# A change to a kernel

A Trainium2 kernel in Tile. Each change is traced through the code before it is run; then its result is given, and at the end why.

## The inputs

From the reference program:

~~~python
D_MODEL = 2048
BATCH = 1
SEQ = 256
DEPTH = 2
HEAD_DIM = 128
GRID_W = 64
NA_HEADS = 8
NA_WIDTH = NA_HEADS * HEAD_DIM
NA_WIN_R = 8
NA_WIN_C = 16
WA_HEADS = 8
WA_KV_HEADS = 2
WA_WIDTH = WA_HEADS * HEAD_DIM
WA_KV_WIDTH = WA_KV_HEADS * HEAD_DIM
WA_WINDOW = 128
WA_BLOCK = 128
MIX_WIDTH = NA_WIDTH + WA_WIDTH
PROJ_SPLITS = (NA_WIDTH, NA_WIDTH, NA_WIDTH, WA_WIDTH, WA_KV_WIDTH, WA_KV_WIDTH)
PROJ_WIDTH = sum(PROJ_SPLITS)
D_FF = 5632
CONV_W = 3
ROPE_THETA = 10000.0
EPS = 1e-6
NEG = -1e30
kernel_name = "hybrid_na_swa_convffn_encoder"
_drawn_inputs = setup_inputs
def setup_inputs(seed: int = 0) -> dict:
    key = jax.random.key(seed)
    ks = jax.random.split(key, 20)
    f32 = jnp.float32
    nrm = lambda k, shp, sc: jax.random.normal(k, shp, f32) * sc
    centre = jnp.zeros((CONV_W, 1), f32).at[CONV_W // 2].set(1.0)
    return {
        "x": nrm(ks[0], (BATCH, SEQ, D_MODEL), 1.0),
        "positions": jnp.arange(SEQ, dtype=jnp.int32),
        "ln1_g": 1.0 + nrm(ks[1], (DEPTH, D_MODEL), 0.02),
        "w_in": nrm(ks[2], (DEPTH, D_MODEL, PROJ_WIDTH), D_MODEL ** -0.5),
        "qn_a": 1.0 + nrm(ks[3], (DEPTH, HEAD_DIM), 0.02),
        "kn_a": 1.0 + nrm(ks[4], (DEPTH, HEAD_DIM), 0.02),
        "rpb": nrm(ks[5], (DEPTH, NA_HEADS, 2 * NA_WIN_R - 1, 2 * NA_WIN_C - 1), 0.1),
        "qn_b": 1.0 + nrm(ks[6], (DEPTH, HEAD_DIM), 0.02),
        "kn_b": 1.0 + nrm(ks[7], (DEPTH, HEAD_DIM), 0.02),
        "sink": nrm(ks[8], (DEPTH, WA_HEADS), 0.5),
        "on_a": 1.0 + nrm(ks[9], (DEPTH, NA_WIDTH), 0.02),
        "on_b": 1.0 + nrm(ks[10], (DEPTH, WA_WIDTH), 0.02),
        "w_out": nrm(ks[11], (DEPTH, MIX_WIDTH, D_MODEL), 0.5 * MIX_WIDTH ** -0.5),
        "ln2_g": 1.0 + nrm(ks[12], (DEPTH, D_MODEL), 0.02),
        "w_up": nrm(ks[13], (DEPTH, D_MODEL, 2 * D_FF), D_MODEL ** -0.5),
        "conv_w": centre[None] + nrm(ks[14], (DEPTH, CONV_W, 2 * D_FF), 0.3),
        "conv_b": nrm(ks[15], (DEPTH, 2 * D_FF), 0.01),
        "w_down": nrm(ks[16], (DEPTH, D_FF, D_MODEL), 0.5 * D_FF ** -0.5),
    }
def setup_inputs(seed=0):
    import zlib
    import numpy as np
    out = dict(_drawn_inputs(seed))
    spreads = {}
    factors = {'ln1_g': 2.709,
     'qn_a': 8.0,
     'kn_a': 8.0,
     'qn_b': 7.474,
     'kn_b': 7.626,
     'sink': 8.0,
     'on_a': 5.636,
     'on_b': 5.418,
     'ln2_g': 4.459,
     'conv_b': 8.0}
    for name, (base, spread) in spreads.items():
        noise = np.random.default_rng([zlib.crc32(name.encode()), seed]).standard_normal(out[name].shape)
        drawn = base * np.exp(spread * noise) if base else spread * noise
        out[name] = __import__('jax').numpy.asarray(drawn.astype(out[name].dtype))
    for name, factor in factors.items():
        out[name] = (out[name] * factor).astype(out[name].dtype)
    return out
~~~

## The kernel

This version passes the check below. Parts that the changes do not touch are left out, as marked.

~~~python
import math
from contextlib import ExitStack
import numpy as np
import concourse.bass as bass
import concourse.tile as tile
from concourse import mybir
from concourse._compat import with_exitstack
from concourse.masks import make_identity
F32 = mybir.dt.float32
F32R = mybir.dt.float32r
I32 = mybir.dt.int32
AF = mybir.ActivationFunctionType
ALU = mybir.AluOpType
AX = mybir.AxisListType
P = 128
L = 2
T = 256
TT = T // P
D = 2048
KD = D // P
HD = 128
NH = 8
GRID_W = 64
WIN_R = 8
WIN_C = 16
WINDOW = 128
FF = 5632
NF = FF // P
FG = 4
CHUNKS = (8, 8, 8, 8, 12)
PART = 8
PAIRS = PART // 2
MIDS = 17
NB = 4
EPS = 1e-6
NEG = -1e30
JOBS = ("va0", "kvb", "qb0", "qb1", "ka0", "qa0", "qa1", "ka1", "va1")
NJ = len(JOBS)
KW = T // 2 + WIN_C // 2 * (T // GRID_W)
SCALE = 1.0 / math.sqrt(HD)
LOAD_AHEAD = 3
SPLIT_AHEAD = 4
AHEAD_PRIO = 40
SHIFT = 48
UP_AT = 56
WARM = 14
SPARE = 3 * (("qT", 3),)
@with_exitstack
def encoder_kernel(
    ctx: ExitStack,
# ... lines 51 to 53 left out
):
    nc = tc.nc
    const = ctx.enter_context(tc.tile_pool(name="const", bufs=1))
    wp = ctx.enter_context(tc.tile_pool(name="wp", bufs=2))
    act = ctx.enter_context(tc.tile_pool(name="act", bufs=1))
    work = ctx.enter_context(tc.tile_pool(name="work", bufs=2))
    psum = ctx.enter_context(tc.tile_pool(name="psum", bufs=4, space=bass.MemoryType.PSUM))
    def load_const(name, shape, src, dt=F32):
        t = const.tile(shape, dt, name=name)
        nc.sync.dma_start(out=t, in_=src)
        return t
    x = const.tile([P, TT, D], F32, name="x")
    const.tile([P, SHIFT], F32, name="shift")
    head = const.tile([P, 2 * L * KD + 2 * T], F32, name="head")
    ln_g = head[:, 0:2 * L * KD].rearrange("p (w l k) -> p w l k", w=2, l=L)
    ident = const.tile([P, P], F32, name="ident")
    make_identity(nc, ident)
    ones = const.tile([P, P], F32, name="ones")
    nc.vector.memset(ones, 1.0)
    power = const.tile([P, TT * 4], F32, name="power")
    nc.vector.memset(power, -0.5)
    halfpi = const.tile([P, 1], F32, name="halfpi")
    nc.vector.memset(halfpi, math.pi / 2)
    def mm(ps, lhsT, rhs, start, stop):
        nc.tensor.matmul(ps, lhsT, rhs, start=start, stop=stop, skip_group_check=True)
    def rsqrt(ps, inv_n, dst, tag):
        v = work.tile(list(dst.shape), F32, name="v_" + tag, bufs=1)
        nc.vector.tensor_scalar(v, ps, inv_n, EPS, op0=ALU.mult, op1=ALU.add)
        e = power[:, 0:math.prod(dst.shape[1:])]
        if len(dst.shape) == 3:
            e = e.rearrange("p (t h) -> p t h", t=TT)
        nc.gpsimd.tensor_tensor(dst, v, e, op=ALU.pow)
    def split(hi, lo, src, scale=None):
        if scale is None:
            high = nc.scalar.activation(hi, src, AF.Copy)
            nc.vector.tensor_sub(lo, src, hi.bitcast(F32))
        else:
            high = nc.scalar.activation(hi, src, AF.Copy, scale=scale)
            nc.vector.scalar_tensor_tensor(lo, src, scale, hi.bitcast(F32),
                                           op0=ALU.mult, op1=ALU.subtract)
        return high
    def add_square(acc, src, first):
        sq = acc if first else work.tile([P, T], F32, name="sq", bufs=2)
        nc.scalar.activation(sq, src, AF.Square)
        if not first:
            nc.gpsimd.tensor_add(acc, acc, sq)
    xs = {}
    st = {}
    def prep_x(l, which, k, src):
        xs[k] = act.tile([P, 2, T], F32R, name=f"xs{k}")
        split(xs[k][:, 0], xs[k][:, 1], src, ln_g[:, which, l, k:k + 1])
    def square_x(nb):
        if nb == 0:
            st["ss"] = act.tile([P, TT, NB + 24], F32, name="ss_x")[:, :, 0:NB]
        for tt in range(TT):
            sq = work.tile([P, TT, T], F32, name="prob", bufs=2)
            nc.scalar.activation(sq.rearrange("p t n -> p (t n)"), x[:, tt, nb * 512:(nb + 1) * 512], AF.Square,
                                 accum_out=st["ss"][:, tt, nb:nb + 1])
    def turn_x(l, which, nb):
        for k in range(4 * nb, 4 * nb + 4, 2):
            ps = psum.tile([P, 2, T], F32, name="S", bufs=2)
            for j in range(2):
                for tt in range(TT):
                    nc.tensor.transpose(ps[:, j, tt * P:(tt + 1) * P], x[:, tt, (k + j) * P:(k + j + 1) * P], ident)
            for j in range(2):
                prep_x(l, which, k + j, ps[:, j, :])
    def stat_x(which):
        v = work.tile([P, TT], F32, name="ssum", bufs=2)
        nc.vector.reduce_sum(v, st["ss"], axis=AX.X)
        st["r1"] = act.tile([P, TT], F32, name="r1")
        rsqrt(v, 1.0 / D, st["r1"], "c2")
        if which == 1:
            d = work.tile([P, 4, HD], F32, name="tq", bufs=2)
            for tt in range(TT):
                nc.vector.tensor_scalar(d[:, tt], ident, st["r1"][:, tt:tt + 1], None, op0=ALU.mult)
            ps = psum.tile([P, T], F32, name="pv", bufs=1)
            mm(ps, ones, d[:, 0:TT].rearrange("p t d -> p (t d)"), True, True)
            st["r2"] = act.tile([P, T], F32, name="acc_b")
            nc.scalar.activation(st["r2"], ps, AF.Copy)
    def stat_o(grp):
        ps = psum.tile([P, TT], F32, name="pv", bufs=1)
        for tt in range(TT):
            mm(ps[:, tt:tt + 1], acc_o[grp][:, tt * P:(tt + 1) * P], ones[:, 0:1], True, True)
        st["ro"] = act.tile([P, TT], F32, name="ro", bufs=2)
        rsqrt(ps, 1.0 / (NH * HD), st["ro"], "c2")
    rope = {}
    def rope_base():
        W = [P, TT, HD // 2]
        posf = const.tile([P, TT], F32, name="posf")
        nc.vector.tensor_copy(posf, par["pos"])
        tmp = work.tile([P, 4, HD], F32, name="tq", bufs=2)
# ... lines 145 to 151 left out
        for _ in range(8):
# ... lines 153 to 157 left out
        def nearest(dst, src, unit):
            magic = 1.5 * 2.0 ** 23 * unit
            nc.vector.tensor_scalar(dst, src, i2p, magic, op0=ALU.mult, op1=ALU.add)
            nc.vector.tensor_scalar(dst, dst, magic, None, op0=ALU.subtract)
        def less(dst, k, c):
            nc.vector.scalar_tensor_tensor(dst, k, -c, dst, op0=ALU.mult, op1=ALU.add)
# ... lines 164 to 179 left out
        sin = const.tile(W, F32, name="sin")
        cos = const.tile(W, F32, name="cos")
        nc.scalar.activation(k2, r, AF.Abs)
        nc.scalar.activation(sin, r, AF.Sin)
        nc.scalar.activation(cos, k2, AF.Sin, scale=-1.0, bias=halfpi)
        rope["sin"], rope["cos"] = sin, cos
    def load_qk_g(l):
        par["qk_g"] = act.tile([P, 4, HD], F32, name="qk_g")
        nc.sync.dma_start(out=par["qk_g"], in_=a["qk_g"][l].partition_broadcast(P))
    def rope_tables(l):
        h = HD // 2
        for n, w, s in (("q", 2, SCALE), ("k", 3, 1.0)):
            ta = act.tile([P, TT, HD], F32, name=f"ta_{n}")
            tb = act.tile([P, TT, HD], F32, name=f"tb_{n}")
            for tt in range(TT):
                g1, g2 = par["qk_g"][:, w, 0:h], par["qk_g"][:, w, h:HD]
                for dst, tr, g, sg in ((ta[:, tt, 0:h], "cos", g1, s), (ta[:, tt, h:HD], "cos", g2, s),
                                       (tb[:, tt, 0:h], "sin", g2, -s), (tb[:, tt, h:HD], "sin", g1, s)):
                    nc.vector.scalar_tensor_tensor(dst, rope[tr][:, tt], sg, g, op0=ALU.mult, op1=ALU.mult)
            rope[n] = ta, tb
        gq = act.tile([P, HD], F32, name="gq")
        nc.vector.tensor_scalar(gq, par["qk_g"][:, 0], SCALE, None, op0=ALU.mult)
        rope["ga"] = gq, par["qk_g"][:, 1]
    qT, kT, V, acc_o = {}, {}, {}, {}
    os = {}
    def evac_v(ps, cols, key):
        n = len(range(*cols.indices(512)))
        if key[0] == "b":
            V[key] = act.tile([P, 2, TT, n], F32R, name="v_b", bufs=1)
            for tt in range(TT):
                split(V[key][:, 0, tt], V[key][:, 1, tt], ps[:, tt, cols], st["r1"][:, tt:tt + 1])
            return
        v = act.tile([P, TT, n], F32, name="v_a", bufs=1)
        for tt in range(TT):
            nc.scalar.activation(v[:, tt, :], ps[:, tt, cols], AF.Copy, scale=st["r1"][:, tt:tt + 1])
        V[key] = v
    def evac_qk(ps, nh, kind):
# ... lines 217 to 219 left out
        ss = work.tile([P, TT, 4], F32, name="ss", bufs=2)
        for tt in range(TT):
            q = work.tile([P, 4, HD], F32, name="qtok", bufs=3)[:, :nh, :]
            nc.scalar.activation(q, ps[:, tt, :n].rearrange("p (h d) -> p h d", h=nh), AF.Copy,
                                 scale=st["r1"][:, tt:tt + 1])
            sq = work.tile([P, 4, HD], F32, name="tq", bufs=2)[:, :nh, :]
# ... lines 226 to 228 left out
        if nh < 4:
            ssv = work.tile([P, TT, nh], F32, name="ssk", bufs=1)
            nc.vector.tensor_copy(ssv, ss[:, :, :nh])
            ss = ssv
        r = work.tile([P, TT, nh], F32, name=f"r_qk{nh}", bufs=2)
        rsqrt(ss, 1.0 / HD, r, f"qk{nh}")
        for tt in range(TT):
# ... lines 236 to 240 left out
            else:
                ta, tb = rope["q" if isq else "k"]
                h = HD // 2
                t = work.tile([P, 4, HD], F32, name="tq", bufs=2)[:, :nh, :]
# ... lines 245 to 247 left out
                nc.vector.tensor_add(q, q, t)
        return qn
    def transpose_qk(qn, nh, store, base, bufs, tag, two_parts):
        for p in range(0, nh, 2):
            ps = psum.tile([P, 2, T], F32, name="tr", bufs=1)
# ... lines 253 to 255 left out
            if two_parts:
                t = [act.tile([P, 2, T], F32R, name=n, bufs=k) for n, k in ((tag, bufs), ("mid", MIDS))]
                split(*t, ps)
                for j in range(2):
                    store[base + p + j] = [w[:, j, :] for w in t]
            else:
                t = act.tile([P, 2, T], F32, name=tag, bufs=bufs)
                nc.scalar.activation(t, ps, AF.Copy)
                for j in range(2):
                    store[base + p + j] = t[:, j, :]
    sm = {}
    def load_bias(l, h):
        b = work.tile([P, TT, KW], F32, name="bias", bufs=2)
        nc.sync.dma_start(out=b, in_=a["bias"][l, h])
        sm["bias", h] = b
    def thrice(ps, w, mv, first, last):
        for i, (p, m) in enumerate(((0, 0), (1, 0), (0, 1))):
            mm(ps, w[p], mv[m], first and i == 0, last and i == 2)
    def scores(l, grp, h):
        q = qT[grp, h]
        k = kT[grp, h if grp == "a" else h // 4]
        ps = psum.tile([P, TT, T], F32, name="S", bufs=2)
        if grp == "a":
            p = prob_a[h % len(prob_a)]
            b = sm.pop(("bias", h))
            keys = [slice(tt * (T - KW), tt * (T - KW) + KW) for tt in range(TT)]
            init = 3e38
        else:
            p = work.tile([P, TT, T], F32, name="prob", bufs=2)
            b = par["mask_b"]
            keys = [slice(0, T)] * TT
            init = par["nsink"][:, l * NH + h:l * NH + h + 1]
        n = keys[0].stop
# ... lines 289 to 293 left out
        nm = work.tile([P, TT], F32, name="nm", bufs=3)
        rs = work.tile([P, TT], F32, name="rs", bufs=3)
# ... lines 296 to 301 left out
        if grp == "b":
            es = work.tile([P, TT], F32, name="es", bufs=2)
# ... lines 304 to 309 left out
    def transpose_p(grp, h):
        p = sm.pop((grp, h))
        ps = psum.tile([P, TT, T], F32, name="tr", bufs=1)
# ... lines 313 to 315 left out
        if grp == "a":
            t = work.tile([P, TT, T], F32, name="pT", bufs=4)
# ... lines 318 to 320 left out
        else:
            t = [work.tile([P, TT, T], F32R, name="pT", bufs=4) for _ in range(2)]
            split(*t, ps)
        sm["T", grp, h] = t
    def values(l, grp, h):
        t = sm.pop(("T", grp, h))
        ps = psum.tile([P, T], F32, name="pv", bufs=1)
        if grp == "a":
# ... lines 329 to 336 left out
        if h == 0:
            acc_o[grp] = act.tile([P, T], F32, name=f"acc_{grp}")
        k = g * NH + h
        os[k] = act.tile([P, 2, T], F32R, name="mid", bufs=MIDS)
        split(os[k][:, 0], os[k][:, 1], ps, par["on_g"][:, l, g, h:h + 1])
        add_square(acc_o[grp], ps, h == 0)
    quanta = []
    side = {}
    def at(q, f, *args, half=1):
        side.setdefault((q, half), []).append((f, args))
    def two(ps, w_h, w_l, mv, first, last):
        mm(ps, w_h, mv, first, False)
        mm(ps[:, 1], w_l, mv[:, 0], False, last)
    def three(ps, terms, hv, lv, first, last, apart=False):
        n = len(terms)
        order = [(x_part, w, tt) for x_part, w in ((0, hv), (1, hv), (0, lv)) for tt in range(TT)]
        if apart:
            order.sort(key=lambda o: o[2])
        for x_part, w, tt in order:
            for i, x2 in enumerate(terms):
                mm(ps[:, tt], x2[:, x_part, tt * P:(tt + 1) * P], w[:, i],
                   first and w is hv and x_part == 0 and i == 0, last and w is lv and i == n - 1)
    cur = {}
    def banks(key, first):
        if first:
            cur[key] = psum.tile([P, TT, 512], F32, name="mm", bufs=2)
        return cur[key]
    def q_win(l, j, u):
        def body(q, half, hi, lo):
            ps = banks("in", u == 0 and half == 0)
            hv, lv = (w.rearrange("p (k n) -> p k n", k=2) for w in (hi, lo))
            k = 4 * u + 2 * half
            three(ps, (xs[k], xs[k + 1]), hv, lv, k == 0, k == KD - 2)
            if half == 0:
                return
            if u == 0 and j == 0 and l > 0:
                load_qk_g(l)
            if u == 2 and j == 1:
                rope_tables(l)
            if u == 3:
                if l == 0 and j == 0:
                    at(q + 4, done_win, q, l, j, ps, half=0)
                else:
                    done_win(q, l, j, ps)
        return body
    def done_win(q, l, j, ps):
        name = JOBS[j]
        if name == "kvb":
            evac_v(ps, slice(256, 512), ("b", 0))
            qn = evac_qk(ps, 2, "kb")
            at(q + 5, transpose_qk, qn, 2, _Keyed(kT, "b"), 0, 1, "kTb", True)
        elif name[0] == "v":
            g = int(name[2])
            evac_v(ps, slice(0, 512), ("a", g))
        else:
            g = int(name[2])
            grp = name[1]
            qn = evac_qk(ps, 4, name[:2])
            at(q + 3, transpose_qk, qn, 4, _Keyed(qT if name[0] == "q" else kT, grp), 4 * g,
               3 if name[0] == "q" else 2, name[0] + "T", grp == "b")
            if name in ("qb0", "qb1", "qa0", "ka1"):
# ... lines 398 to 405 left out
    def add_x(nb, ps, r=None):
        xv = x[:, :, nb * 512:(nb + 1) * 512]
        if r is None and not isinstance(ps, _Both):
            nc.vector.tensor_add(xv, xv, ps)
        elif r is None:
            for tt in range(TT):
                nc.vector.tensor_add(xv[:, tt], xv[:, tt], ps[:, tt])
        else:
            for tt in range(TT):
                nc.vector.scalar_tensor_tensor(xv[:, tt], ps[:, tt], r[:, tt:tt + 1], xv[:, tt],
                                               op0=ALU.mult, op1=ALU.add)
    def q_wout(l, grp, nb, u):
        def body(q, half, hi, lo):
            g = 0 if grp == "a" else 1
            ps = banks("out", u == 0 and half == 0)
            hv, lv = (w.rearrange("p (k n) -> p k n", k=2) for w in (hi, lo))
            h = 4 * u + 2 * half
            three(ps, (os[g * NH + h], os[g * NH + h + 1]), hv, lv, h == 0, h == NH - 2)
            if nb == 0 and u == 0 and half == 1:
                stat_o(grp)
            if u == 1 and half == 1:
                if grp == "b":
                    add_x(nb, ps, st["ro"])
                else:
                    whole_x(q, l, 1, nb, ps, st["ro"])
        return body
    def whole_x(q, l, which, nb, ps, r=None, after=(1, 0)):
        with tc.high_priority(offset=4 * AHEAD_PRIO if nb == NB - 1 else 0):
            add_x(nb, ps, r)
        at(q + after[0], square_x, nb, half=after[1])
        at(q + after[0], turn_x, l, which, nb, half=after[1])
        if nb == NB - 1:
            at(q + 1, stat_x, which)
    gs = {}
    count = {}
    def middle(l, f):
        name, bufs = "mid", MIDS
        if f >= NF - CHUNKS[-1]:
            k = count[l] = count.get(l, 0) + 1
            if k > MIDS:
                name, bufs = SPARE[k - MIDS - 1]
        return act.tile([P, 2, T], F32R, name=name, bufs=bufs)
    def q_up(l, f, u):
        def body(q, half, hi, lo):
            if u == 0 and half == 0:
                cur["up"] = psum.tile([P, 2, 2, T], F32, name="mm", bufs=2)
            ps = cur["up"]
            hv, lv = (w.rearrange("p (k j n) -> p k j n", k=4, j=2) for w in (hi, lo))
            for j in range(2):
                for kk in range(4):
                    k = 8 * u + 4 * half + kk
                    two(ps[:, j], hv[:, kk, j], lv[:, kk, j], xs[k], k == 0, k == KD - 1)
            if u == 1 and half == 1:
                glu(l, f, ps)
        return body
    def glu(l, f, ps):
        ux = halo[f % 2]
        r = T // GRID_W
        t = work.tile([P, 2, T], F32, name="prob", bufs=2)
        nc.scalar.activation(t, ps[:, :, 0], AF.Copy)
        nc.vector.tensor_add(t, t, ps[:, :, 1])
        nc.vector.tensor_mul(ux[:, :, r:r + T], t, st["r2"][:, None, :].to_broadcast([P, 2, T]))
        nc.gpsimd.tensor_copy(ux[:, :, 1:r], ux[:, :, T:T + r - 1])
        nc.gpsimd.tensor_copy(ux[:, :, T + r:T + 2 * r - 1], ux[:, :, r + 1:2 * r])
        y = work.tile([P, 2, T], F32, name="pT", bufs=4)
        for j in range(2):
            c = j * NF + f
            w0, w1, w2, b = (par["conv"][:, l, i, c:c + 1] for i in range(4))
            nc.scalar.activation(y[:, j, :], ux[:, j, r:r + T], AF.Identity, scale=w1, bias=b)
            for w, o in ((w0, 0), (w2, 2 * r)):
                nc.vector.scalar_tensor_tensor(y[:, j, :], ux[:, j, o:o + T], w, y[:, j, :],
                                               op0=ALU.mult, op1=ALU.add)
        nc.scalar.activation(t[:, 0, :], y[:, 0, :], AF.Silu)
        m = work.tile([P, T], F32, name="bias", bufs=2)
        nc.vector.tensor_mul(m, t[:, 0, :], y[:, 1, :])
        gs[f] = middle(l, f)
        split(gs[f][:, 0], gs[f][:, 1], m)
        ms[f] = m
        if f % 2 and f < NF - CHUNKS[-1] + PART:
            sums_mid(l, f // 2, ms.pop(f - 1), ms.pop(f))
    ms, ss = {}, {}
    def sums_mid(l, p, m1, m2):
        a, b = slice(0, P), slice(P, T)
        v = work.tile([P, 4, HD], F32, name="tq", bufs=2)
        nc.vector.tensor_add(v[:, 0], m1[:, b], m2[:, b])
        nc.vector.tensor_sub(v[:, 1], v[:, 0], m1[:, a])
        nc.vector.tensor_sub(v[:, 2], m1[:, a], m1[:, b])
        nc.vector.tensor_sub(v[:, 3], m2[:, a], v[:, 1])
        for i in range(2):
            t = middle(l, 2 * p)
            split(t[:, 0], t[:, 1], v[:, 2 * i:2 * i + 2].rearrange("p j n -> p (j n)"))
            for j in range(2):
                ss[p, 2 * i + j] = t[:, :, j * P:(j + 1) * P]
    def q_seven(l, c, i):
        f = sum(CHUNKS[:c]) + 2 * i
        p = f // 2
        a, b = slice(0, P), slice(P, T)
        def body(q, part, hi, lo):
            if i == 0 and part == 0:
                t = psum.tile([P, 2, 512], F32, name="mm", bufs=2)
                ps = {1: t[:, 0], 6: t[:, 1]}
                for n, name, k in ((5, "S", 2), (7, "S", 2), (3, "tr", 1), (4, "pv", 1)):
                    ps[n] = psum.tile([P, 512], F32, name=name, bufs=k)
                cur["seven"] = ps
            ps = cur["seven"]
            hv, lv = (w.rearrange("p (k n) -> p k n", k=2) for w in (hi, lo))
            todo = (((3, ss[p, 3]), (1, gs[f][:, :, a])),
                    ((7, ss[p, 2]), (5, ss[p, 0])),
                    ((4, gs[f + 1][:, :, b]), (6, ss[p, 1])))[part]
            for j, (n, x2) in enumerate(todo):
                for x_part, w in ((0, hv), (1, hv), (0, lv)):
                    mm(ps[n], x2[:, x_part], w[:, j], i == 0 and x_part == 0 and w is hv,
                       i == PAIRS - 1 and w is lv)
            if i == PAIRS - 1 and part == 2:
                with tc.high_priority(offset=AHEAD_PRIO):
                    add_seven(ps)
        return body
    def add_seven(ps):
        t = work.tile([P, 4, HD], F32, name="tq", bufs=2).rearrange("p a d -> p (a d)")
        x11, x12 = x[:, 0, 0:512], x[:, 0, 512:1024]
        x21, x_2, x2_ = x[:, 1, 0:512], x[:, :, 512:1024], x[:, 1, 0:1024].rearrange("p (j n) -> p j n", j=2)
        both = lambda v: v[:, None, :].to_broadcast([P, 2, 512])
        nc.vector.tensor_add(x11, x11, ps[1])
        nc.scalar.activation(t, ps[1], AF.Copy)
        nc.vector.tensor_add(t, t, ps[6])
        nc.vector.tensor_add(x12, x12, t)
        nc.vector.tensor_add(x12, x12, ps[3])
        nc.vector.tensor_add(x_2, x_2, both(ps[5]))
        nc.vector.tensor_add(t, t, ps[7])
        nc.vector.tensor_add(x2_, x2_, both(t))
        nc.vector.tensor_sub(x21, x21, ps[4])
    def leave_x(q, l, nb, after):
        if l + 1 < L:
            at(q + after[0], square_x, nb, half=after[1])
            at(q + after[0], turn_x, l + 1, 0, nb, half=after[1])
            if nb == NB - 1:
                at(q + after[0], stat_x, 0)
        else:
            m = slice(nb * 512, (nb + 1) * 512)
            for tt in range(TT):
                nc.sync.dma_start(out=out[:, tt, m], in_=x[:, tt, m])
    def q_plain(l, c):
        f0 = sum(CHUNKS[:c])
        def body(q, half, hi, lo):
            if half == 0:
                cur["dn"] = psum.tile([P, TT, 512], F32, name="mm", bufs=2)
            ps = cur["dn"][:, 0]
            hv, lv = (w.rearrange("p (k n) -> p k n", k=2) for w in (hi, lo))
            for x_part, w in ((0, hv), (1, hv), (0, lv)):
                for i in range(2):
                    mm(ps, gs[f0 + 4 * half + 2 * i + 1][:, x_part, 0:P], w[:, i],
                       half == 0 and i == 0 and x_part == 0 and w is hv, half == 1 and i == 1 and w is lv)
            if half == 1:
                xv = x[:, 0, 0:512]
                nc.vector.tensor_add(xv, xv, ps)
        return body
    def q_down(l, c, nb, g):
        f0, nf, i0 = sum(CHUNKS[:c]), CHUNKS[c], FG * g
        def body(q, half, hi, lo):
            if nb >= 2:
                if nf > PART and i0 == 0 and half == 0:
                    cur["dn"] = psum.tile([P, TT, 512], F32, name="mm", bufs=2)
                ps = cur["dn"]
            elif half == 0:
                ps = cur["dn", nb] = (psum.tile([P, TT, 512], F32, name="mm", bufs=2) if nb == 0 else
                                      _Both(*(psum.tile([P, 512], F32, name=n, bufs=1) for n in ("tr", "pv"))))
            else:
                ps = cur["dn", nb]
            hv, lv = (w.rearrange("p (k n) -> p k n", k=2) for w in (hi, lo))
            i = i0 + 2 * half
            last = l == L - 1 and c == len(CHUNKS) - 1 and nb == NB - 1
            cut = nf - FG if last or nb < 2 else 0
            if last and i >= cut:
                if i == cut:
                    add_x(nb, ps)
                    cur["end"] = [psum.tile([P, 512], F32, name="S", bufs=2) for _ in range(TT)]
                ps = _Both(*cur["end"])
            three(ps, (gs[f0 + i], gs[f0 + i + 1]), hv, lv, i in (0, cut), i in (cut - 2, nf - 2),
                  last and i == nf - 2)
            if i < nf - 2:
                return
            if last:
                for tt in range(TT):
                    xv = x[:, tt, nb * 512:(nb + 1) * 512]
                    nc.vector.tensor_add(xv, xv, ps[:, tt])
                    for j in range(2):
                        m = slice(nb * 512 + j * 256, nb * 512 + (j + 1) * 256)
                        (nc.sync, nc.scalar)[j].dma_start(out=out[:, tt, m], in_=x[:, tt, m])
                return
            with tc.high_priority(offset=4 * AHEAD_PRIO if c == len(CHUNKS) - 1 and nb == NB - 1 else 0):
                add_x(nb, ps)
            if c == len(CHUNKS) - 1:
                leave_x(q, l, nb, ((3, 0), (1, 1), (5, 0), (1, 1))[nb])
        return body
    for l in range(L):
        for j in range(NJ):
            for u in range(4):
                quanta.append((a["w_in"][l, j, u], q_win(l, j, u), ""))
        for grp in "ba":
            for nb in range(NB):
                for u in range(2):
                    quanta.append((a["w_out"][l, 0 if grp == "a" else 1, nb, u], q_wout(l, grp, nb, u), ""))
        f = 0
        for c, nf in enumerate(CHUNKS):
            up = lambda f: [(a["w_up"][l, f, u], q_up(l, f, u), "up") for u in range(2)]
            down = lambda nb, g: [(a["w_down"][l, sum(CHUNKS[:c]) // FG + g, nb], q_down(l, c, nb, g), "")]
            seven = lambda i: [(a["w_seven"][l, c, i], q_seven(l, c, i), "seven")]
            end = sum(CHUNKS[:c]) + PART + 1
            while f < end:
                quanta += up(f)
                f += 1
            quanta.append((a["w_plain"][l, c], q_plain(l, c), ""))
            if nf == PART:
                for i in range(PAIRS):
                    quanta += seven(i) + down(2 + i // 2, i % 2)
            else:
                for i in range(PAIRS):
                    quanta += seven(i)
                    if f < NF:
                        quanta += up(f)
                        f += 1
                for nb, g in ((2, 0), (2, 1), (2, 2), (0, 2), (3, 0), (1, 2), (3, 1), (3, 2)):
                    quanta += down(nb, g)
    steps = [(q, h) for q in range(len(quanta)) for h in range(3 if quanta[q][2] == "seven" else 2)]
    raw, hl, left, loads, highs = {}, {}, {}, {}, {}
    def load(q, parts=1):
        if q < len(quanta):
            raw[q] = wp.tile([P, 2048], F32, name="raw", bufs=3)
            left[q] = 3 if quanta[q][2] == "seven" else 2
            m = 2048 // parts
            for j in range(parts):
                loads[q] = nc.sync.dma_start(out=raw[q][:, j * m:(j + 1) * m], in_=quanta[q][0][:, j * m:(j + 1) * m])
    def split_seven(w, part, hi, lo):
        hv, lv = (t.rearrange("p (k n) -> p k n", k=2) for t in (hi, lo))
        if part == 1:
            nc.vector.tensor_sub(w[:, 1:3], w[:, 1:3], w[:, 2:4])
            nc.vector.tensor_add(w[:, 3], w[:, 3], w[:, 1])
            nc.vector.tensor_sub(w[:, 0], w[:, 3], w[:, 0])
        return split(hv, lv, (w[:, 1::2], w[:, 1:3], w[:, 0::3])[part])
    def split_w(s, parts=1):
        if s < len(steps):
            q, half = steps[s]
            kind = quanta[q][2]
            o = UP_AT if kind == "up" else 0
            hl[s] = tuple(wp.tile([P, 1024 + 64], F32R, name=t, bufs=SPLIT_AHEAD + 1)[:, o:o + 1024]
                          for t in ("whi", "wlo"))
            with tc.high_priority(offset=AHEAD_PRIO if s >= KD // 2 else 0):
                if kind == "seven":
                    highs[s] = split_seven(raw[q].rearrange("p (k n) -> p k n", k=4), half, *hl[s])
                else:
                    m = 1024 // parts
                    for j in range(parts):
                        highs[s] = split(*(t[:, j * m:(j + 1) * m] for t in hl[s]),
                                         raw[q][:, half * 1024 + j * m:half * 1024 + (j + 1) * m])
            left[q] -= 1
            if left[q] == 0:
                del raw[q]
                load(q + LOAD_AHEAD)
    xT = []
    nc.scalar.dma_start(out=head, in_=a["head"])
    for i in range(KD // 2):
        if i == 0:
            xT.append(head[:, 2 * L * KD:].rearrange("p (j t) -> p j t", j=2))
            continue
        xT.append(act.tile([P, 2, T], F32, name="mid", bufs=MIDS))
        if i < 3:
            nc.scalar.dma_start(out=xT[i], in_=a["xT"][:, 2 * i:2 * i + 2, :])
        if i == 1:
            nc.scalar.activation(const.tile([P, 1], F32, name="junk"), halfpi, AF.Copy)
    def first_x(i):
        for j in range(2):
            prep_x(0, 0, 2 * i + j, xT[i][:, j, :])
    load(0, 4)
    load(1)
    for i in range(3, KD // 2):
        nc.sync.dma_start(out=xT[i], in_=a["xT"][:, 2 * i:2 * i + 2, :])
        if i == 5:
            load(2)
    par = {}
    def load_x(nb):
        n = slice(nb * 512, (nb + 1) * 512)
        with tc.issue_after(loads[LOAD_AHEAD + nb].ins):
            nc.sync.dma_start(out=x[:, :, n], in_=a["x"][:, :, n])
    def square_first(nb):
        with tc.issue_after(highs[2 * (LOAD_AHEAD + nb) + 1].ins):
            square_x(nb)
    def load_rest():
        with tc.issue_after(loads[LOAD_AHEAD + NB].ins):
            load_small()
    def load_small():
        par["mask_b"] = xT[0]
        nc.sync.dma_start(out=par["mask_b"], in_=a["mask_b"])
        for n, shape, src in (
                ("sink", [P, L * NH], a["sink"].partition_broadcast(P)),
                ("on_g", [P, L, 2, NH], a["on_g"]),
                ("conv", [P, L, 4, 2 * NF], a["conv"])):
            par[n] = load_const(n, shape, src)
        par["nsink"] = const.tile([P, L * NH], F32, name="nsink")
        nc.vector.tensor_scalar(par["nsink"], par["sink"], -1.0, None, op0=ALU.mult)
    prob_a = []
    halo = []
    for i in range(2):
        halo.append(const.tile([P, 2, T + 2 * T // GRID_W], F32, name=f"halo{i}"))
        nc.gpsimd.memset(halo[i], 0.0)
    for i in range(3):
        prob_a.append(const.tile([P, TT, T], F32, name=f"prob_a{i}"))
        nc.gpsimd.memset(prob_a[i], 0.0)
    ps = psum.tile([P, T], F32, name="pv", bufs=1)
    for i in range(WARM):
        mm(ps[:, 0:P], ones, ones, True, True)
    for i in range(SPLIT_AHEAD):
        first_x(i)
        split_w(i, 2 if i == 0 else 1)
    for n, shape, dt, src in (
            ("pos", [P, TT], I32, a["pos"]),
            ("inv", [P, HD // 2], F32, a["inv"].partition_broadcast(P))):
        par[n] = load_const(n, shape, src, dt)
    load_qk_g(0)
    for nb in range(NB):
        at(1 + nb, load_x, nb, half=0)
        at(3 + nb, square_first, nb, half=0)
    at(7, stat_x, 0, half=0)
# ... lines 728 to 731 left out
    for s, (q, half) in enumerate(steps):
# ... lines 733 to 739 left out
    def __init__(self, *tiles):
        self.tiles = tiles
    def __getitem__(self, i):
        return self.tiles[i[1]][i[0]]
class _Keyed:
    def __init__(self, d, k):
        self.d, self.k = d, k
    def __setitem__(self, i, v):
        self.d[self.k, i] = v
def _layout(inputs):
# ... lines 750 to 753 left out
    down = np.arange(T).reshape(rows, GRID_W).T.reshape(-1)
# ... lines 755 to 761 left out
    o["head"] = c(np.concatenate([ln_g.reshape(P, -1), o["xT"][:, :2].reshape(P, -1)], 1))
    o["qk_g"] = c(np.stack([f["qn_a"], f["kn_a"], f["qn_b"], f["kn_b"]], 1))
    o["sink"] = c(f["sink"].reshape(-1))
    o["on_g"] = c(np.stack([f["on_a"], f["on_b"]], 1).reshape(L, 2, NH, P).transpose(3, 0, 1, 2))
    conv = np.concatenate([f["conv_w"], f["conv_b"][:, None]], 1)
    o["conv"] = c(conv.reshape(L, 4, 2 * NF, P).transpose(3, 0, 1, 2))
    w = f["w_in"]
    qa, ka, va, qb = (w[:, :, i * 1024:(i + 1) * 1024] for i in range(4))
    kvb = w[:, :, 4096:]
    h = slice(0, 512), slice(512, 1024)
    js = {"kvb": kvb, "qb0": qb[..., h[0]], "qb1": qb[..., h[1]], "va0": va[..., h[0]], "va1": va[..., h[1]],
          "ka0": ka[..., h[0]], "ka1": ka[..., h[1]], "qa0": qa[..., h[0]], "qa1": qa[..., h[1]]}
    wi = np.stack([js[j] for j in JOBS], 1)
    o["w_in"] = c(wi.reshape(L, NJ, 4, 4, P, 512).transpose(0, 1, 2, 4, 3, 5)).reshape(L, NJ, 4, P, 2048)
    o["w_out"] = c(f["w_out"].reshape(L, 2, 2, 4, P, NB, 512).transpose(0, 1, 5, 2, 4, 3, 6)).reshape(
        L, 2, NB, 2, P, 2048)
    o["w_up"] = c(f["w_up"].reshape(L, 2, 8, P, 2, NF, P).transpose(0, 5, 1, 3, 2, 4, 6)).reshape(
        L, NF, 2, P, 2048)
    wd = f["w_down"]
    n = NF // PART
    four = wd[:, :n * PART * P, :1024].reshape(L, n, PART // 2, 2, P, 2, 512)
    o["w_seven"] = c(np.stack([four[:, :, :, k, :, m] for k, m in ((1, 0), (1, 1), (0, 1), (0, 0))], 4)).reshape(
        L, n, PART // 2, P, 2048)
    o["w_plain"] = c(four[:, :, :, 1, :, 0].transpose(0, 1, 3, 2, 4)).reshape(L, n, P, 2048)
    o["w_down"] = c(f["w_down"].reshape(L, NF // FG, FG, P, NB, 512).transpose(0, 1, 4, 3, 2, 5)).reshape(
        L, NF // FG, NB, P, 2048)
    r, cc = np.arange(T) // GRID_W, np.arange(T) % GRID_W
    wr = min(WIN_R, rows)
    r0 = np.clip(r - wr // 2, 0, rows - wr)
    c0 = np.clip(cc - WIN_C // 2, 0, GRID_W - WIN_C)
    inside = ((cc[None] >= c0[:, None]) & (cc[None] < c0[:, None] + WIN_C)
              & (r[None] >= r0[:, None]) & (r[None] < r0[:, None] + wr))
    dr = np.clip(r[None] - r[:, None], -(WIN_R - 1), WIN_R - 1) + WIN_R - 1
    dc = np.clip(cc[None] - cc[:, None], -(WIN_C - 1), WIN_C - 1) + WIN_C - 1
    bias = np.full((L, NH, T, T), NEG, np.float32)
    bias[:, :, inside] = f["rpb"][:, :, dr[inside], dc[inside]]
    bias = bias[:, :, down][:, :, :, down]
    bias = np.stack([bias[:, :, tt * P:(tt + 1) * P, tt * (T - KW):tt * (T - KW) + KW] for tt in range(TT)], 2)
    o["bias"] = c(bias.transpose(0, 1, 3, 2, 4))
    i = np.arange(T)
    mb = np.where(np.abs(i[:, None] - i[None]) <= WINDOW, np.float32(0), np.float32(NEG))
    mb = mb[down][:, down]
    o["mask_b"] = c(mb.reshape(TT, P, T).transpose(1, 0, 2).astype(np.float32))
    return o
def kernel(**inputs):
# ... lines 807 to 811 left out
    for name, arr in _layout(inputs).items():
        arrays[f"in_{name}"] = arr
        args[name] = nc.dram_tensor(f"in_{name}", arr.shape, mybir.dt.from_np(arr.dtype),
                                    kind="ExternalInput").ap()
    out = nc.dram_tensor("out_0", (P, TT, D), F32, kind="ExternalOutput").ap()
# ... lines 817 to 822 left out
~~~

## The check

Each version is built for the chip and then run in the instruction-level simulator with its race detector on. The run must end, and the outputs must be finite and agree with the reference within bounds. A version can fail by a data race, a semaphore race, a deadlock, NaN or inf, wrong values, a read of memory that it has not written, or a refusal by the build. The simulator fills memory that was never written with NaN and refuses most reads of bytes that still belong to an earlier tile. Tile gives a tile its slot at its first write; tiles of one tag take their slots in the order in which the code first writes them, while other ready work may be reordered; a deadlock over slots is found when the kernel is built. The race detector takes semaphore waits and drains, with what follows from them, as order. Queue order serves between TensorE's matmuls and transposes, except in the row-tile case below; on another engine it does not order a compute instruction's write after an earlier compute instruction's read, whatever the distance. It also counts as data races, when nothing orders them, two engines on one PSUM bank and 32-partition quadrant, reads included; two matmuls from different row tiles of one tiling mode into one bank and quadrant; and two Pool instructions in which different Q7 cores both read or both write the same 16 partitions, the cores being counted from each operand's start partition. A wait on an engine's compute instruction covers its earlier compute instructions. Most reads of SBUF or PSUM bytes last written under another tensor's name are refused, padding included.

## Change 1, to the kernel above

~~~diff
--- before.py
+++ after.py
@@ -30,6 +30,7 @@
 CHUNKS = (8, 8, 8, 8, 12)
 PART = 8
 PAIRS = PART // 2
+WHOLE = (0, 2)
 MIDS = 17
 NB = 4
 EPS = 1e-6
@@ -44,7 +45,8 @@
 SHIFT = 48
 UP_AT = 56
 WARM = 14
-SPARE = 3 * (("qT", 3),)
+MIDDLE = MIDS * (("mid", MIDS, 1),) + 3 * (("qT", 3, 1),) + 2 * (("kT", 2, 1),) + (
+    ("kTb", 1, 1), ("v_a", 1, 2), ("v_b", 1, 2))
 @with_exitstack
 def encoder_kernel(
     ctx: ExitStack,
@@ -264,6 +266,14 @@
                 for j in range(2):
                     store[base + p + j] = t[:, j, :]
     sm = {}
+    prob_a = []
+    def tile_a(n):
+        t = act.tile([P, 2 * (T + 32)], F32, name="prob_a", bufs=3)[:, 0:2 * n].rearrange("p (t n) -> p t n", t=2)
+        nc.gpsimd.memset(t, 0.0)
+        return t
+    def load_conv(l):
+        par["conv"] = act.tile([P, 4, 2 * NF], F32, name="conv")
+        nc.sync.dma_start(out=par["conv"], in_=a["conv"][:, l])
     def load_bias(l, h):
         b = work.tile([P, TT, KW], F32, name="bias", bufs=2)
         nc.sync.dma_start(out=b, in_=a["bias"][l, h])
@@ -341,6 +351,7 @@
         split(os[k][:, 0], os[k][:, 1], ps, par["on_g"][:, l, g, h:h + 1])
         add_square(acc_o[grp], ps, h == 0)
     quanta = []
+    late = set()
     side = {}
     def at(q, f, *args, half=1):
         side.setdefault((q, half), []).append((f, args))
@@ -373,6 +384,9 @@
                 load_qk_g(l)
             if u == 2 and j == 1:
                 rope_tables(l)
+            if u == 0 and j == 2:
+                prob_a[:] = [tile_a(T) for _ in range(3)]
+                load_conv(l)
             if u == 3:
                 if l == 0 and j == 0:
                     at(q + 4, done_win, q, l, j, ps, half=0)
@@ -438,17 +452,22 @@
             at(q + 1, stat_x, which)
     gs = {}
     count = {}
-    def middle(l, f):
-        name, bufs = "mid", MIDS
-        if f >= NF - CHUNKS[-1]:
-            k = count[l] = count.get(l, 0) + 1
-            if k > MIDS:
-                name, bufs = SPARE[k - MIDS - 1]
-        return act.tile([P, 2, T], F32R, name=name, bufs=bufs)
+    halo = []
+    free = []
+    def middle():
+        if not free:
+            name, bufs, n = MIDDLE[count["mid"] % len(MIDDLE)]
+            count["mid"] += 1
+            t = act.tile([P, n, 2, T], F32R, name=name, bufs=bufs)
+            free.extend(t[:, i] for i in range(n))
+        return free.pop(0)
     def q_up(l, f, u):
         def body(q, half, hi, lo):
             if u == 0 and half == 0:
                 cur["up"] = psum.tile([P, 2, 2, T], F32, name="mm", bufs=2)
+                if f == 0:
+                    count["mid"] = 0
+                    halo[:] = [tile_a(T + 2 * T // GRID_W) for _ in range(2)]
             ps = cur["up"]
             hv, lv = (w.rearrange("p (k j n) -> p k j n", k=4, j=2) for w in (hi, lo))
             for j in range(2):
@@ -470,7 +489,7 @@
         y = work.tile([P, 2, T], F32, name="pT", bufs=4)
         for j in range(2):
             c = j * NF + f
-            w0, w1, w2, b = (par["conv"][:, l, i, c:c + 1] for i in range(4))
+            w0, w1, w2, b = (par["conv"][:, i, c:c + 1] for i in range(4))
             nc.scalar.activation(y[:, j, :], ux[:, j, r:r + T], AF.Identity, scale=w1, bias=b)
             for w, o in ((w0, 0), (w2, 2 * r)):
                 nc.vector.scalar_tensor_tensor(y[:, j, :], ux[:, j, o:o + T], w, y[:, j, :],
@@ -478,7 +497,7 @@
         nc.scalar.activation(t[:, 0, :], y[:, 0, :], AF.Silu)
         m = work.tile([P, T], F32, name="bias", bufs=2)
         nc.vector.tensor_mul(m, t[:, 0, :], y[:, 1, :])
-        gs[f] = middle(l, f)
+        gs[f] = middle()
         split(gs[f][:, 0], gs[f][:, 1], m)
         ms[f] = m
         if f % 2 and f < NF - CHUNKS[-1] + PART:
@@ -492,11 +511,11 @@
         nc.vector.tensor_sub(v[:, 2], m1[:, a], m1[:, b])
         nc.vector.tensor_sub(v[:, 3], m2[:, a], v[:, 1])
         for i in range(2):
-            t = middle(l, 2 * p)
+            t = middle()
             split(t[:, 0], t[:, 1], v[:, 2 * i:2 * i + 2].rearrange("p j n -> p (j n)"))
             for j in range(2):
                 ss[p, 2 * i + j] = t[:, :, j * P:(j + 1) * P]
-    def q_seven(l, c, i):
+    def q_seven(l, c, i, g=0):
         f = sum(CHUNKS[:c]) + 2 * i
         p = f // 2
         a, b = slice(0, P), slice(P, T)
@@ -518,12 +537,13 @@
                        i == PAIRS - 1 and w is lv)
             if i == PAIRS - 1 and part == 2:
                 with tc.high_priority(offset=AHEAD_PRIO):
-                    add_seven(ps)
+                    add_seven(ps, 1024 * g)
         return body
-    def add_seven(ps):
+    def add_seven(ps, n):
         t = work.tile([P, 4, HD], F32, name="tq", bufs=2).rearrange("p a d -> p (a d)")
-        x11, x12 = x[:, 0, 0:512], x[:, 0, 512:1024]
-        x21, x_2, x2_ = x[:, 1, 0:512], x[:, :, 512:1024], x[:, 1, 0:1024].rearrange("p (j n) -> p j n", j=2)
+        x1, x2 = slice(n, n + 512), slice(n + 512, n + 1024)
+        x11, x12 = x[:, 0, x1], x[:, 0, x2]
+        x21, x_2, x2_ = x[:, 1, x1], x[:, :, x2], x[:, 1, n:n + 1024].rearrange("p (j n) -> p j n", j=2)
         both = lambda v: v[:, None, :].to_broadcast([P, 2, 512])
         nc.vector.tensor_add(x11, x11, ps[1])
         nc.scalar.activation(t, ps[1], AF.Copy)
@@ -544,7 +564,7 @@
             m = slice(nb * 512, (nb + 1) * 512)
             for tt in range(TT):
                 nc.sync.dma_start(out=out[:, tt, m], in_=x[:, tt, m])
-    def q_plain(l, c):
+    def q_plain(l, c, g=0):
         f0 = sum(CHUNKS[:c])
         def body(q, half, hi, lo):
             if half == 0:
@@ -556,7 +576,7 @@
                     mm(ps, gs[f0 + 4 * half + 2 * i + 1][:, x_part, 0:P], w[:, i],
                        half == 0 and i == 0 and x_part == 0 and w is hv, half == 1 and i == 1 and w is lv)
             if half == 1:
-                xv = x[:, 0, 0:512]
+                xv = x[:, 0, 1024 * g:1024 * g + 512]
                 nc.vector.tensor_add(xv, xv, ps)
         return body
     def q_down(l, c, nb, g):
@@ -607,27 +627,39 @@
                     quanta.append((a["w_out"][l, 0 if grp == "a" else 1, nb, u], q_wout(l, grp, nb, u), ""))
         f = 0
         for c, nf in enumerate(CHUNKS):
-            up = lambda f: [(a["w_up"][l, f, u], q_up(l, f, u), "up") for u in range(2)]
             down = lambda nb, g: [(a["w_down"][l, sum(CHUNKS[:c]) // FG + g, nb], q_down(l, c, nb, g), "")]
-            seven = lambda i: [(a["w_seven"][l, c, i], q_seven(l, c, i), "seven")]
-            end = sum(CHUNKS[:c]) + PART + 1
-            while f < end:
-                quanta += up(f)
-                f += 1
-            quanta.append((a["w_plain"][l, c], q_plain(l, c), ""))
-            if nf == PART:
+            seven = lambda i, g=0: [(a["w_seven"][l, c, g, i], q_seven(l, c, i, g), "seven")]
+            plain = lambda g=0: [(a["w_plain"][l, c, g], q_plain(l, c, g), "")]
+            def ups(n):
+                nonlocal f
+                while f < n:
+                    late.add(len(quanta) + 1)
+                    quanta.extend((a["w_up"][l, f, u], q_up(l, f, u), "up") for u in range(2))
+                    f += 1
+            ups(sum(CHUNKS[:c]) + PART + 1)
+            quanta += plain()
+            if c in WHOLE:
+                for g in range(2):
+                    if g:
+                        quanta += plain(g)
+                    for i in range(PAIRS):
+                        quanta += seven(i, g)
+                        ups(f + 1)
+            elif nf == PART:
                 for i in range(PAIRS):
-                    quanta += seven(i) + down(2 + i // 2, i % 2)
+                    quanta += seven(i)
+                    if i % 2 == 0:
+                        ups(f + 1)
+                    else:
+                        quanta += down(2 + i // 2, 0) + down(2 + i // 2, 1)
             else:
                 for i in range(PAIRS):
                     quanta += seven(i)
-                    if f < NF:
-                        quanta += up(f)
-                        f += 1
+                    ups(min(f + 1, NF))
                 for nb, g in ((2, 0), (2, 1), (2, 2), (0, 2), (3, 0), (1, 2), (3, 1), (3, 2)):
                     quanta += down(nb, g)
     steps = [(q, h) for q in range(len(quanta)) for h in range(3 if quanta[q][2] == "seven" else 2)]
-    raw, hl, left, loads, highs = {}, {}, {}, {}, {}
+    raw, hl, left, loads, highs, lows = {}, {}, {}, {}, {}, {}
     def load(q, parts=1):
         if q < len(quanta):
             raw[q] = wp.tile([P, 2048], F32, name="raw", bufs=3)
@@ -642,21 +674,36 @@
             nc.vector.tensor_add(w[:, 3], w[:, 3], w[:, 1])
             nc.vector.tensor_sub(w[:, 0], w[:, 3], w[:, 0])
         return split(hv, lv, (w[:, 1::2], w[:, 1:3], w[:, 0::3])[part])
+    def low(s):
+        kind = quanta[steps[s][0]][2]
+        o = UP_AT if kind == "up" else 0
+        return wp.tile([P, 1024 + 64], F32R, name="wlo", bufs=SPLIT_AHEAD + 2)[:, o:o + 1024]
     def split_w(s, parts=1):
         if s < len(steps):
             q, half = steps[s]
             kind = quanta[q][2]
             o = UP_AT if kind == "up" else 0
-            hl[s] = tuple(wp.tile([P, 1024 + 64], F32R, name=t, bufs=SPLIT_AHEAD + 1)[:, o:o + 1024]
-                          for t in ("whi", "wlo"))
+            hi = wp.tile([P, 1024 + 64], F32R, name="whi", bufs=SPLIT_AHEAD + 1)[:, o:o + 1024]
+            w = slice(half * 1024, (half + 1) * 1024)
             with tc.high_priority(offset=AHEAD_PRIO if s >= KD // 2 else 0):
-                if kind == "seven":
-                    highs[s] = split_seven(raw[q].rearrange("p (k n) -> p k n", k=4), half, *hl[s])
+                if s in lows:
+                    lo = lows.pop(s)
+                    highs[s] = nc.scalar.activation(hi, raw[q][:, w], AF.Copy)
+                elif kind == "seven":
+                    lo = low(s)
+                    highs[s] = split_seven(raw[q].rearrange("p (k n) -> p k n", k=4), half, hi, lo)
                 else:
+                    lo = low(s)
                     m = 1024 // parts
                     for j in range(parts):
-                        highs[s] = split(*(t[:, j * m:(j + 1) * m] for t in hl[s]),
+                        highs[s] = split(*(t[:, j * m:(j + 1) * m] for t in (hi, lo)),
                                          raw[q][:, half * 1024 + j * m:half * 1024 + (j + 1) * m])
+                hl[s] = hi, lo
+                if half == 0 and q in late:
+                    w = slice(1024, 2048)
+                    lo = lows[s + 1] = low(s + 1)
+                    nc.scalar.activation(lo, raw[q][:, w], AF.Copy, scale=-1.0)
+                    nc.gpsimd.dma_start(out=lo, in_=quanta[q][0][:, w], accum_op=ALU.add)
             left[q] -= 1
             if left[q] == 0:
                 del raw[q]
@@ -697,19 +744,10 @@
         nc.sync.dma_start(out=par["mask_b"], in_=a["mask_b"])
         for n, shape, src in (
                 ("sink", [P, L * NH], a["sink"].partition_broadcast(P)),
-                ("on_g", [P, L, 2, NH], a["on_g"]),
-                ("conv", [P, L, 4, 2 * NF], a["conv"])):
+                ("on_g", [P, L, 2, NH], a["on_g"])):
             par[n] = load_const(n, shape, src)
         par["nsink"] = const.tile([P, L * NH], F32, name="nsink")
         nc.vector.tensor_scalar(par["nsink"], par["sink"], -1.0, None, op0=ALU.mult)
-    prob_a = []
-    halo = []
-    for i in range(2):
-        halo.append(const.tile([P, 2, T + 2 * T // GRID_W], F32, name=f"halo{i}"))
-        nc.gpsimd.memset(halo[i], 0.0)
-    for i in range(3):
-        prob_a.append(const.tile([P, TT, T], F32, name=f"prob_a{i}"))
-        nc.gpsimd.memset(prob_a[i], 0.0)
     ps = psum.tile([P, T], F32, name="pv", bufs=1)
     for i in range(WARM):
         mm(ps[:, 0:P], ones, ones, True, True)
@@ -779,10 +817,10 @@
         L, NF, 2, P, 2048)
     wd = f["w_down"]
     n = NF // PART
-    four = wd[:, :n * PART * P, :1024].reshape(L, n, PART // 2, 2, P, 2, 512)
-    o["w_seven"] = c(np.stack([four[:, :, :, k, :, m] for k, m in ((1, 0), (1, 1), (0, 1), (0, 0))], 4)).reshape(
-        L, n, PART // 2, P, 2048)
-    o["w_plain"] = c(four[:, :, :, 1, :, 0].transpose(0, 1, 3, 2, 4)).reshape(L, n, P, 2048)
+    four = wd[:, :n * PART * P].reshape(L, n, PART // 2, 2, P, 2, 2, 512)
+    o["w_seven"] = c(np.stack([four[:, :, :, k, :, :, m] for k, m in ((1, 0), (1, 1), (0, 1), (0, 0))], 5).transpose(
+        0, 1, 4, 2, 3, 5, 6)).reshape(L, n, 2, PART // 2, P, 2048)
+    o["w_plain"] = c(four[:, :, :, 1, :, :, 0].transpose(0, 1, 4, 3, 2, 5)).reshape(L, n, 2, P, 2048)
     o["w_down"] = c(f["w_down"].reshape(L, NF // FG, FG, P, NB, 512).transpose(0, 1, 4, 3, 2, 5)).reshape(
         L, NF // FG, NB, P, 2048)
     r, cc = np.arange(T) // GRID_W, np.arange(T) % GRID_W
~~~

### Trace

**Step 1. The hunks in order.**
- `WHOLE = (0, 2)` names two chunks that run q_seven for both column halves.
- `MIDDLE` replaces SPARE: 17 mid, 3 qT, 2 kT, 1 kTb, and v_a and v_b with two pieces each.
- `tile_a` and `load_conv` move prob_a, halo and conv from const to act.
- `late` is a new set. `if u == 0 and j == 2` makes prob_a and loads conv.
- `middle()` cycles over MIDDLE with a `free` list, and halo is made at f == 0.
- glu reads the per-layer conv. sums_mid calls `middle()`.
- q_seven, add_seven and q_plain take g, an offset of 1024*g columns of x.
- The quanta order changes: ups now sit between sevens in every chunk.
- `low`, `lows` and split_w change: wlo gets 6 slots, and an accumulating DMA forms lo for late quanta.
- The const halo, prob_a and conv are removed. `_layout` gives w_seven and w_plain a g axis.

**Step 2. Middle slots.** MIDDLE has 17+3+2+1+1+1+... entries; counted properly, 17+3+2+1+1 is 24 with v_a included, and one more for v_b makes 25.

**Step 3. Correction of that count.** The entries are 17, 3, 2, then kTb, v_a, v_b: 25 allocations. They give 17+3+2+1+2+2 = 27 pieces. Chunk 0 fills 16 pieces (8 gs, 8 sums). Through the first pass f reaches 12 inclusive: gs8 to gs12 and sums of two pairs, 9 more, total 25. `plain(1)` and `seven(0, 1)` come before f = 13, and the latter ends the life of gs0, gs1 and their two sums. f = 13 adds 3 pieces, numbers 25 to 27; piece 27 takes the first mid slot, whose reader seven(0,1) precedes it. Per layer 44 + 40 = 84 pieces are taken: 3*27 = 81, then 3 single mids, so `free` is empty at the end and `count["mid"] = 0` restarts cleanly.

**Step 4. Is a late lo correct?** For u = 1, half 0, ScalarE writes `lo = -round(w)` for half 1, then `nc.gpsimd.dma_start(out=lo, in_=..., accum_op=ALU.add)` adds w. The result is w - hi. The Trainium skill's DMA page allows accumulate and cast only from GpSimd, and a float32r destination casts; this one is issued from gpsimd. The next step does `lows.pop(s)` and writes only hi from the same raw half, which stays in `raw[q]` until `left[q] == 0`. The accumulating DMA reads and writes lo, the same tile ScalarE wrote, so Tile orders it after that write and before the matmuls. `late.add(len(quanta) + 1)` is the u = 1 quantum, as intended. That closes on the tile dependency.

**Step 5. Columns of w_down.** c = 0 and 2: plain and seven for g = 0, 1 cover all 2048 columns. c = 1, 3: g = 0 plus down(2,·), down(3,·). c = 4 is as before. In `_layout` the reshape is (L, n, pair, k, P, g, m, 512). Selecting k and m leaves (L, n, pair, P, g, 512); stacking at axis 5 and transposing (0,1,4,2,3,5,6) gives (L, n, g, pair, P, 4, 512), which matches `a["w_seven"][l, c, g, i]`. w_plain becomes (L, n, g, P, pair, 512), also right.

**Step 6. Conv, halo and prob_a.** `load_conv(l)` at j == 2 precedes glu; the layer-1 copy waits for the layer-0 reads through the one slot. tile_a writes 2n elements by memset before they are used: n = 256 for prob_a, 264 for halo, both within 576. Three slots serve 3 prob_a, then 2 halo after the scores.

**Step 7. Which ups fall inside chunk 1?** After c = 0, `ups(9)` and eight `ups(f + 1)` leave f = 17. At c = 1, `ups(17)` adds none. The order is then: plain, seven(0), up 17, seven(1), down(2,0), down(2,1), seven(2), up 18, seven(3), down(3,0), down(3,1).

**Step 8. PSUM tag mm, two slots, in chunk 1.** q_plain: `cur["dn"] = psum.tile([P, TT, 512], F32, name="mm", bufs=2)`, call it A. seven(0) part 0: `t = psum.tile([P, 2, 512], F32, name="mm", bufs=2)`, call it B. up 17: `cur["up"] = psum.tile([P, 2, 2, T], F32, name="mm", bufs=2)`, call it C. Is A free by then, with plain's add done? For `nb >= 2`, q_down allocates an mm tile only under `if nf > PART and i0 == 0 and half == 0`. Here nf = 8 and PART = 8, so the test is false and `ps = cur["dn"]` is A. The diff leaves these lines alone. A is accessed up to `add_x` after down(3,1). B is accessed up to add_seven after seven(3). C therefore waits for seven(3), which is written after up 17.

In the old order no mm tile was made between plain and the last down except B, so two slots sufficed. In chunk 4 `nf > PART` gives down its own tile and A ends at plain's add; chunks 0 and 2 use no down.

**Step 9. Can TensorE slip past up 17?** Suppose the scheduler takes seven(1) first, since it is ready. whi has 5 slots. The 4 steps of up 17 hold four of them until their matmuls run. The fifth could serve seven(1), down(2,·) and seven(2) in turn: 3+4+3 steps. Then up 18's first step must write its whi, as tiles of one tag are first written in code order. Its matmuls write D, an mm tile behind C, so the fifth slot stays held. seven(3) part 0 needs another whi slot, and none can be freed. B waits for seven(3), C waits for A or B, and whi waits for up 17. The circle is closed even with the freest reordering.

**Step 10. Remaining places.** WHOLE chunks: plain(1) allocates mm after B's last reader in seven(3, 0), with the ups' tiles cycling in the other slot; seven(0,1) takes the slot freed next. No further hold appears. Lines left out (scores, `done_win`, the step loop) do not touch the mm holders of chunk 1, as far as the printed uses show.

**Step 11. Weighing.** The values, layout and accumulating DMA trace through. The slot cycle over mm and whi in chunk 1 of layer 0 holds for every schedule and is met at the build. The forecast is a deadlock.

Verdict before the run: it deadlocks (chance of passing: 7 in 100).

### Result

The version deadlocked.

~~~text
DeadlockException: Deadlock detected!
Tile conv_10231 (needed by I-10232, InstDMACopy from kernel.py::276) is waiting for a slot of tag 'conv' (without tag= or offset=, a tile's tag is its name) of pool 'act' (bufs=1); all of that tag's slots are held by conv_653.
Tile prob_a_10227 (needed by I-10228, InstMemset from kernel.py::272) is waiting for a slot of tag 'prob_a' (without tag= or offset=, a tile's tag is its name) of pool 'act' (bufs=3); all of that tag's slots are held by prob_a_10225, prob_a_3062, prob_a_3064.
Tile mm_5397 (needed by I-5398, InstMatmult from kernel.py::80) is waiting for a slot of tag 'mm' (without tag= or offset=, a tile's tag is its name) of pool 'psum' (bufs=2); all of that tag's slots are held by mm_5335, mm_5359.
Tile raw_5617 (needed by I-5618, InstDMACopy from kernel.py::669) is waiting for a slot of tag 'raw' (without tag= or offset=, a tile's tag is its name) of pool 'wp' (bufs=3); all of that tag's slots are held by raw_5513, raw_5535, raw_5582.
Tile whi_5613 (needed by I-5615, InstActivation from kernel.py::90) is waiting for a slot of tag 'whi' (without tag= or offset=, a tile's tag is its name) of pool 'wp' (bufs=5); all of that tag's slots are held by whi_5342, whi_5353, whi_5370, whi_5383, whi_5596.
If the tiles on a line above must be live at the same time, raise bufs= for their tag or give some of them another tag.
  line 855, in kernel: with tile.TileContext(nc, schedule_with_timeline_sim=True) as tc:
~~~

## Trying a fix

Step 8 found it: mm_5335 is the tile of q_plain, kept for q_down, mm_5359 that of seven, mm_5397 that of up 17. Step 9 explains the whi line; raw, conv and prob_a follow. q_down must open its own tile in eight-row chunks too.

~~~diff
--- before.py
+++ after.py
@@ -584,5 +584,5 @@
         def body(q, half, hi, lo):
             if nb >= 2:
-                if nf > PART and i0 == 0 and half == 0:
+                if i0 == 0 and half == 0:
                     cur["dn"] = psum.tile([P, TT, 512], F32, name="mm", bufs=2)
                 ps = cur["dn"]
~~~

The tile of q_plain now ends at its add, so up 17, down(2), up 18 and down(3) pass in turn through one mm slot while seven keeps the other. Each down pair starts its banks at i = 0. No buffer is added, and the moved const tiles outweigh the extra wlo slot. Left over is what the deadlock may have hidden: the accumulating DMA into a float32r tile, and the middle pieces, which trace through. Chance of passing: 83 in 100.

The patched version passed the check.

The run confirms the slot cure. It does not prove the accumulating DMA or the `middle` pieces one by one, nor was the patched version run on a chip. "Eight-row chunks" is wrong: `nf == PART` means eight blocks of 128 rows. The patch cures the fault and keeps all of the change. It gives up only the tile shared by `q_plain` and `q_down`. The one line mends chunk 3 too.

## Why change 1 failed

A tile kept in a dictionary for a later user holds its slot through everything written in between, so those quanta have one `mm` slot fewer. The reuse in `q_down` also stands in the first passing kernel. There, a `PART` chunk made no `mm` tile other than that of `q_seven` between plain and the last down, so two slots were enough.

On a chip. The build stops while the instructions are being ordered, so no program exists and nothing reaches a chip.

The trace in hindsight. The forecast was right. Steps 7 and 8 decided it, and step 9 closed the circle over the five `whi` slots. One sentence is false: step 10 says that no further hold appears, but chunk 3 is also outside `WHOLE` with `nf == PART`, has the same order, and holds the two tiles across an up in the same way. The forecast does not depend on it. Recounted: 25 allocations and 27 pieces in `MIDDLE`, 84 pieces per layer, f = 17 after chunk 0, and 3 + 4 + 3 steps through the fifth slot. Step 9 rested partly on the step loop, whose lines are left out. The deadlock left the accumulating DMA and the weight layout of steps 4 and 5 untested; the patched version ran with both and passed.

To carry over. When quanta that take a PSUM tag are moved between others, list every tile of that tag still live at the new place, including one kept in a dictionary for later reuse, and compare the count with `bufs`. Then check whether a slot's release must come after the waiting tile, by the first-write order of any tag or because it needs what the waiting tile feeds.
